# A change to a kernel

A Trainium2 kernel in raw Bass. Each change is traced through the code before it is run; then its result is given, and at the end why.

## The inputs

From the reference program:

~~~python
D_MODEL = 2048
BATCH = 1
SEQ = 256
DEPTH = 1
CHUNK = 64
N_MIXERS = 3
HEAD_DIM = 64
ROPE_THETA = 10000.0
MAX_START_FRAME = 4096
RMS_EPS = 1e-6
SUBLN_EPS = 1e-5
MASK_VALUE = -1e30
SWA_WINDOW = 128
SWA_WINDOW_CHUNKS = SWA_WINDOW // CHUNK
SWA_Q_HEADS = D_MODEL // HEAD_DIM
SWA_KV_HEADS = 8
SWA_GROUP = SWA_Q_HEADS // SWA_KV_HEADS
DIFF_HEADS = D_MODEL // (2 * HEAD_DIM)
DIFF_Q_BLOCK = 128
RWKV_HEAD = 64
RWKV_HEADS = D_MODEL // RWKV_HEAD
RWKV_DECAY_LORA = 96
RWKV_AAA_LORA = 96
RWKV_GATE_LORA = 256
RWKV_LNX_EPS = 64e-5
FFN_HIDDEN = ((8 * D_MODEL // 3 + 255) // 256) * 256
N_SWA_LAYERS = (DEPTH + N_MIXERS - 1) // N_MIXERS
N_DIFF_LAYERS = (DEPTH + N_MIXERS - 2) // N_MIXERS
N_RWKV_LAYERS = DEPTH // N_MIXERS
kernel_name = "hybrid_swa_diff_rwkv7_adaln_sandwich"
~~~

The reference program's inputs, by name, type and shape:

~~~text
x: float32 [1, 256, 2048]
c: float32 [1, 2048]
positions: int32 [1, 256]
mod_w: float32 [1, 2048, 12288]
mod_b: float32 [1, 12288]
norm_g: float32 [1, 4, 2048]
ffn_w_in: float32 [1, 2048, 11264]
ffn_w_out: float32 [1, 5632, 2048]
swa_w_qkv: float32 [1, 2048, 3072]
swa_w_o: float32 [1, 2048, 2048]
swa_sinks: float32 [1, 32]
diff_w_qkv: float32 [0, 2048, 6144]
diff_w_o: float32 [0, 2048, 2048]
diff_lambda: float32 [0, 4, 64]
diff_subln_g: float32 [0, 128]
rwkv_mu: float32 [0, 6, 2048]
rwkv_w_rkv: float32 [0, 3, 2048, 2048]
rwkv_w_o: float32 [0, 2048, 2048]
rwkv_w0: float32 [0, 2048]
rwkv_w1: float32 [0, 2048, 96]
rwkv_w2: float32 [0, 96, 2048]
rwkv_a0: float32 [0, 2048]
rwkv_a1: float32 [0, 2048, 96]
rwkv_a2: float32 [0, 96, 2048]
rwkv_g1: float32 [0, 2048, 256]
rwkv_g2: float32 [0, 256, 2048]
rwkv_k_k: float32 [0, 2048]
rwkv_k_a: float32 [0, 2048]
rwkv_r_k: float32 [0, 32, 64]
rwkv_lnx_g: float32 [0, 2048]
rwkv_lnx_b: float32 [0, 2048]
~~~

## The kernel

This version passes the check below. Parts that the changes do not touch are left out, as marked.

~~~python
from contextlib import ExitStack
import concourse.bass as bass
from concourse import mybir
P = 128
F32 = mybir.dt.float32
F32R = mybir.dt.float32r
I32 = mybir.dt.int32
ACT = mybir.ActivationFunctionType
ALU = mybir.AluOpType
AX = mybir.AxisListType
D = 2048
T = 256
HB = T // P
KT = D // P
N = 512
NB = D // N
# ... lines 17 to 19 left out
QH = D // HD
KVH = 8
KVW = KVH * HD
F = 5632
FB = F // N
FT = F // P
SCALE = float(HD) ** -0.5
RMS_EPS = 1e-6
WP = 4
WRING = 4
SRING = 2
MHALF = D // 2
# ... lines 32 to 36 left out
G_F2 = G_F1 + 2 * WP * FB
SH_M, SC_M, GT_M, SH_F, SC_F, GT_F = (NB * n for n in range(6))
# ... lines 39 to 41 left out
def after(q, s, n=1):
    return q + (s + n) // 4, (s + n) % 4
def build(nc, x, crow, cT, mod_h, pos, invf, mod_w, modbT, gT, w_qkv, w_o, sinks, w_in, w_out, out):
    with ExitStack() as ctx:
# ... lines 46 to 49 left out
        raw = sb("raw", [P, WRING, WP, N])
        whi = sb("whi", [P, SRING, WP, N], F32R)
        wlo = sb("wlo", [P, SRING, WP, N], F32R)
        mbase = (nc.sbuf_base + 31) // 32 * 32
        mraw = sb("mraw", [P, MRING, MHALF])
        whi_m, wlo_m = (nc.alloc_sbuf_tensor_at(n, [P, WP, N], F32R, offset=mbase + u * WP * N * 4)[:, :, :]
                        for u, n in enumerate(("whi_m", "wlo_m")))
        cb = sb("cb", [P, D])
# ... lines 58 to 76 left out
        ssq = sb("ssq", [P, HB, NB])
        stat = sb("stat", [P, 16])
# ... lines 79 to 85 left out
        ctx.enter_context(nc.sbuf_tensor("arena", [P, 80 * 256], F32))
        def at(name, kb, shape, dt=F32):
            return nc.alloc_sbuf_tensor_at(name, shape, dt, offset=base + int(kb * 1024))
        x0 = at("x0", 32, [P, HB, D])
        nT = at("nT", 48, [P, KT, T])
        posi = at("posi", 72, [P, HB], I32)
        posf = at("posf", 73, [P, HB])
        freq = at("freq", 73.5, [P, HALF])
        ccol = at("ccol", 64, [P, KT])
        ccz = at("ccz", 78, [P, KT, 32])
        gacc = at("gacc", 67, [P, 2, N])
        graw = [at(f"graw{s}", 8 * s, [P, GP * N])[:, :] for s in range(GRING)]
        oThi = at("oThi", 0, [P, KT, T], F32R)
        oTlo = at("oTlo", 16, [P, KT, T], F32R)
        qs = at("qs", 32, [P, HB, N])
        qs0 = at("qs0", 70, [P, HB, N])
        q1a, q1b, q1c = (at(f"q1{e}", kb, [P, HB, N]) for e, kb in (("a", 74), ("b", 32), ("c", 36)))
        qr = at("qr", 36, [P, HB, N])
        rtmp = at("rtmp", 40, [P, HB, N])
        kr = at("kr", 44, [P, HB, KVW])
        gacc2 = at("gacc2", 44, [P, 2, N])
        qT = at("qT", 48, [P, 4, 4, CHUNK])
        kT = at("kT", 52, [P, 4, T])
        vr = at("vr", 56, [P, HB, KVW])
        vS = at("vS", 60, [P, KVW])
        pS = at("pS", 62, [P, 2, 2, 4, P])
# ... lines 112 to 117 stand in the diff
        x1 = at("x1", 48, [P, HB, D])
        grow = at("grow", 64, [P, D])
        diag1 = at("diag1", 72, [P, 8, P])
        junk = at("junk", 76, [P, N])
        hf = at("hf", 76, [P, 2, 4 * P])
        nq3 = at("nq3", 72, [P, 4, T])
        guT = at("guT", 0, [P, FT, T])
        diag3 = at("diag3", 44, [P, 8, P])
        sg = at("sg", 72, [P, HB, N])
        gu = at("gu", 76, [P, HB, N])
        ps = ctx.enter_context(nc.psum_tensor("ps", [P, 8, N], F32))
        def gated(b, e):
            k = 16 + 2 * (NB * b + e)
            return guT[:, k:k + 2].rearrange("p k t -> p (k t)")
        w_loaded = [sem(f"w_loaded{s}") for s in range(WRING)]
        hi_done, lo_half, lo_done = sem("hi_done"), sem("lo_half"), sem("lo_done")
        pe_done = sem("pe_done")
        m_loaded = [sem(f"m_loaded{s}") for s in range(MRING)]
        g_loaded = [sem(f"g_loaded{s}") for s in range(GRING)]
        gate_loaded = [sem(f"gate_loaded{s}") for s in range(2)]
        late_loaded = [sem(f"late_loaded{s}") for s in range(4)]
        acc_step = sem("acc_step")
        cz_zero, g_step, g_evac, reduced, mod_added = (
            sem(n) for n in ("cz_zero", "g_step", "g_evac", "reduced", "mod_added"))
        cb_in, g_in, gain_in, cb_pe = sem("cb_in"), sem("g_in"), sem("gain_in"), sem("cb_pe")
# ... lines 143 to 157 left out
            sem(n) for n in ("sc_pe", "rmax", "m_ready", "es_sum", "es_done"))
        p_exp, den_sum, r_ready, p_act = (
            sem(n) for n in ("p_exp", "den_sum", "r_ready", "p_act"))
        pt_pe, pt_act = sem("pt_pe"), sem("pt_act")
        pv_pe, oThi_done, oT_ready = sem("pv_pe"), sem("oThi_done"), sem("oT_ready")
        vc, diag_done, diag_pe, grow_done = sem("vc"), sem("diag_done"), sem("diag_pe"), sem("grow_done")
        ysq, ychain, yms, yrs, z_done = sem("ysq"), sem("ychain"), sem("yms"), sem("yrs"), sem("z_done")
        x1_done, x1sq, n2_act, n2_dve, n2_pe, hf2_act = (sem(n) for n in ("x1_done", "x1sq", "n2_act", "n2_dve", "n2_pe", "hf2_act"))
        hf2, hhi2, h2_ready, a2 = (sem(n) for n in ("hf2", "hhi2", "h2_ready", "a2"))
        nq_done, f3_done, h3_hi, h3_ready = sem("nq_done"), sem("f3_done"), sem("h3_hi"), sem("h3_ready")
        f_half, silu_done, gu_done, gu_pe, guT_done = (
            sem(n) for n in ("f_half", "silu_done", "gu_done", "gu_pe", "guT_done"))
        gk_hi, gk_lo = sem("gk_hi"), sem("gk_lo")
        y2_bank, y2sq, y2sum, y2ms, y2rs, y2_step, y2_gated, y2_diag, y2_pe, y2_act, stored = (
            sem(n) for n in ("y2_bank", "y2sq", "y2sum", "y2ms", "y2rs", "y2_step", "y2_gated", "y2_diag", "y2_pe", "y2_act", "stored"))
        def vector_of(k):
            return MOD_ORDER[k // MPN]
        def done_of(n):
            return MPN * (MOD_ORDER.index(n) if isinstance(n, int) and n < GT_F else n - 8)
        def split_of(q, s):
            g = 4 * q + s if isinstance(q, int) else 0
            if g == 12:
                return whi_g[:, :, :], wlo_g[:, :, :]
            if g in (36, 37):
                e = slice(8 * (g - 36), 8 * (g - 35))
# ... lines 183 to 188 stand in the diff
        def piece_of(j):
            return 2 * (j // 4) + j % 2, j // 2 % 2
        block = ctx.enter_context(nc.Block())
        @block.sync
        def _(sp):
            def load_w(q, s, src, first=False):
                if not first:
                    for done in (hi_done, lo_done):
                        sp.wait_ge(done, 4 * q + s - 3)
                sp.dma_start(raw[:, s], src).then_inc(w_loaded[s], 16)
            def load_g(n, j):
                p = GP * n + j
                if p >= GRING:
                    sp.wait_ge(g_step, p - GRING + 1)
                sp.dma_start(graw[p % GRING], mod_h[n, j]).then_inc(g_loaded[p % GRING], 16)
            def load_m(n, j):
                if not (isinstance(n, int) and n == 4 and j < 4):
                    sp.wait_ge(acc_step, done_of(n) + j - 3)
                f, half = piece_of(j)
                src = mod_w[bass.ds(4 * (n - 4 if isinstance(n, int) and n < 8 else n - 8) + f, 1), :,
                            half * MHALF:(half + 1) * MHALF]
                sp.dma_start(mraw[:, j % 4], src.rearrange("a p k -> p (a k)")).then_inc(m_loaded[j % 4], 16)
            def block_src(w, r, col):
                return w[bass.ds(col, 1), r].rearrange("a p t n -> p (a t) n")
            sp.dma_start(ccol[:, :], cT).then_inc(c_in, 16)
            sp.dma_start(cb[0:1, :], crow).then_inc(cb_in, 16)
            def load_first_w(g):
                load_w(g // 4, g % 4, block_src(w_qkv, g // 4, (NB, 0, NB + 1, 1)[g % 4]), first=g < 4)
# ... lines 217 to 228 left out
            def load_mods(m, count):
                for k in range(m, m + count):
                    load_m(vector_of(k), k % MPN)
            for j in range(GP):
                load_g(0, j)
                load_mods(2 * j, 2)
            load_first_w(0)
            load_first_w(1)
            for c in range(3):
                load_g(c + 1, 0)
                load_mods(8 * c + 8, 2)
                load_g(c + 1, 1)
                load_mods(8 * c + 10, 2)
# ... lines 242 to 245 left out
                load_mods(8 * c + 12, 4)
# ... lines 247 to 250 left out
            load_mods(32, 2)
            load_block(16)
            load_mods(34, 1)
            load_block(17)
            load_mods(35, 2)
            load_block(18)
            load_block(19)
            load_mods(37, 1)
            load_block(20)
            load_block(21)
            load_mods(38, 2)
            load_block(22)
            load_mods(40, 2)
            load_block(23)
            load_mods(42, 2)
            load_block(24)
            load_mods(44, 2)
            load_block(25)
            load_mods(46, 1)
            load_block(26)
            load_mods(47, 3)
            load_block(27)
            load_mods(50, 1)
            load_block(28)
            load_mods(51, 4)
            load_block(29)
            load_mods(55, 2)
            load_block(30)
            load_mods(57, 2)
            load_block(31)
            load_mods(59, 3)
            load_block(32)
            load_mods(62, 2)
            load_block(33)
            load_mods(64, 3)
            load_block(34)
            load_mods(67, 4)
            load_block(35)
            load_mods(71, 2)
            load_block(36)
            load_mods(73, 2)
            load_block(37)
            load_mods(75, 2)
            sp.wait_ge(oT_ready, 8)
            for b in range(HB):
                sp.dma_start(x1[:, b], x[b * P:(b + 1) * P, :]).then_inc(x1_in, 16)
            load_block(38)
            load_mods(77, 2)
            load_block(39)
            load_mods(79, 1)
            for g in range(40, 48):
                load_block(g)
            sp.wait_ge(pe_done, 41)
            load_mods(80, 4)
            load_block(48)
            load_mods(84, 2)
            load_block(49)
            load_mods(86, 2)
# ... lines 309 to 317 stand in the diff
                for u in range(2):
                    for s in range(4):
                        col = FB + i if u == 0 else i + 1
                        load_w(11 + 2 * i + u, s, block_src(w_in, s, col))
                        if with_mod:
                            for j in F_MOD[4 * u + s]:
                                load_m(GT_F - 2 + i, j)
            with sp.Fori(2, 6) as i:
                f1_ahead(i, True)
            with sp.Fori(6, FB - 1) as i:
                f1_ahead(i, False)
            for s in range(4):
                load_w(11 + 2 * (FB - 1), s, block_src(w_in, s, 2 * FB - 1))
            with sp.Fori(0, FT // 4) as i:
                for s in range(4):
                    src = w_out.rearrange("(k s p) (a n) -> s p k a n", p=P, s=4, n=N)[s][:, bass.ds(i, 1)]
                    load_w(G_F2 // 4 + i, s, src)
            for b, e, done, count in ((0, 0, y2_step, 1), (0, 1, y2_step, 2), (0, 2, y2_step, 3), (0, 3, y2_act, 1),
                                      (1, 0, y2_step, 4), (1, 1, y2_step, 5), (1, 2, y2_step, 6), (1, 3, y2_act, 2)):
                sp.wait_ge(done, count)
                cs = slice(e * N, (e + 1) * N)
                sp.dma_start(out[b * P:(b + 1) * P, cs], x1[:, b, cs]).then_inc(stored, 16)
            sp.wait_ge(stored, 16 * NB * HB)
        @block.scalar
        def _(act):
            A = nc.scalar.activation
            def hi(q, s):
                act.wait_ge(w_loaded[s], 16 * (q + 1))
                g = 4 * q + s
                if not isinstance(g, int):
                    act.wait_ge(pe_done, g - 1)
                elif g >= SRING:
                    act.wait_ge(pe_done, PE_FREES.get(g, g - 1))
                if isinstance(g, int) and g == 12:
                    act.wait_ge(g_step, 15)
                if isinstance(g, int) and g == 40:
                    act.wait_ge(acc_step, MPN * 10)
                A(split_of(q, s)[0], raw[:, s], ACT.Copy).then_inc(hi_done, 1)
# ... lines 356 to 364 left out
            for e in range(NB):
# ... lines 366 to 368 left out
            for b in range(HB):
                A(nT[:, 8 * b:8 * b + 8].rearrange("p k t -> p (k t)"), x0[:, b], ACT.Square,
                  accum_out=ssq[:, b, 0:1]).then_inc(xsq, 1)
# ... lines 372 to 402 left out
            hi(0, 0)
            for c in range(4):
# ... lines 405 to 408 left out
                hi(c, 1)
# ... lines 410 to 413 left out
                if c < 3:
                    hi(c, 2)
                    hi(c, 3)
                    q1_part(c, 0)
                    sums_out(c + 1)
                    hi(c + 1, 0)
# ... lines 420 to 458 left out
            def hi_of(g):
                hi(g // 4, g % 4)
# ... lines 461 to 521 left out
            def square_y(w):
                for b in range(HB):
# ... lines 524 to 526 left out
                    A(junk[:, :], y[:, b, w * N:(w + 1) * N], ACT.Square,
                      accum_out=ssq[:, b, w:w + 1]).then_inc(ysq, 1)
# ... lines 529 to 565 left out
            def squares_y3(b):
                half_ready(half_done, 9, 9, b)
                A(y[:, b, 3 * N:], ps[:, b], ACT.Square, accum_out=ssq[:, b, 3:4]).then_inc(ysq, 1)
            def squares_x1(b):
                for e in range(4):
                    cs = slice(e * N, (e + 1) * N)
                    act.wait_ge(x1_done, 4 * b + e + 1)
                    A(y[:, b, cs], x1[:, b, cs], ACT.Square, accum_out=ssq[:, b, e:e + 1]).then_inc(x1sq, 1)
# ... lines 574 to 588 left out
                    act.wait_ge(hf2_act, MOD_ACT.index(n) + 1)
                act.wait_ge(pe_done, 39 + r // 2)
                A(hThi[:, 4 * r:4 * r + 4, b * P:(b + 1) * P],
                  hf[:, n % 2].rearrange("p (k t) -> p k t", t=P), ACT.Copy).then_inc(hhi2, 1)
            def nq_out(b):
                act.wait_ge(n2_pe, 4 * b + 4)
                A(nq3[:, :, b * P:(b + 1) * P], ps[:, H2_BANKS[4 * b + 3]].rearrange("p (k t) -> p k t", t=P),
                  ACT.Copy).then_inc(nq_done, 1)
            hi(10, 0)
            squares_y3(0)
            hi(10, 1)
            squares_x1(0)
            hi(10, 2)
            h2_mod_act(1)
            h2_hi(0)
            squares_y3(1)
            h2_hi(1)
            h2_mod_act(2)
            h2_hi(2)
            squares_x1(1)
            hi(10, 3)
            act.wait_ge(yrs, 4)
            A(y[:, 1, D // 2:], x1[:, 1, D // 2:], ACT.Copy, scale=rstd[:, 3:4]).then_inc(n2_act, 1)
            nq_out(0)
            h2_hi(4)
            h2_hi(5)
# ... lines 615 to 625 stand in the diff
                A(sg[:, b], ps[:, b], ACT.Silu).then_inc(silu_done, 1)
            hi(13, 2)
            hi(13, 3)
            act.wait_ge(gu_done, 2)
            for b in range(HB):
                act.wait_ge(f_half if b == 0 else pe_done, 55 if b else 3)
                A(sg[:, b], ps[:, 4 + b], ACT.Silu).then_inc(silu_done, 1)
            act.wait_ge(gu_pe, 1)
            A(guT[:, 0:4, 0:P], ps[:, 2].rearrange("p (k t) -> p k t", t=P), ACT.Copy).then_inc(guT_done, 1)
            hi(14, 0)
            def f1(i, tail):
                q = 10 + 2 * i
                for u in range(2):
                    for s in range(4):
                        if tail and u == 1 and s == 3:
                            gk(0, 0)
                        hi(*after(q + u, s))
                        if u == 0 and s == 1:
                            act.wait_ge(gu_pe, 2 * i - 1)
                            A(guT[:, bass.ds(4 * i - 4, 4), 0:P],
                              ps[:, 6].rearrange("p (k t) -> p k t", t=P), ACT.Copy).then_inc(guT_done, 1)
                        if u == 0 and s == 3:
                            act.wait_ge(gu_done, 2 * i)
                            for b in range(HB):
                                half_ready(f_half, 2 * i + 1, q, b)
                                A(sg[:, b], ps[:, b], ACT.Silu).then_inc(silu_done, 1)
                        if tail and u == 1 and s in (0, 2):
                            grow_evac(s // 2, 4, 4)
            def gk(i, s):
                act.wait_ge(pe_done, G_F2 + 4 * i + s - 3)
                if isinstance(i, int) and i == 0 and s == 0:
                    act.wait_ge(guT_done, 2 * (FB - 1))
                A(hThi[:, s], guT[:, bass.ds(4 * i + s, 1)].rearrange("p k t -> p (k t)"),
                  ACT.Copy).then_inc(gk_hi, 1)
            with act.Fori(2, FB - 1) as i:
                f1(i, False)
            f1(FB - 1, True)
            act.wait_ge(gu_pe, 2 * FB - 1)
            A(guT[:, 4 * FB - 4:4 * FB, 0:P], ps[:, 6].rearrange("p (k t) -> p k t", t=P),
              ACT.Copy).then_inc(guT_done, 1)
            q2 = G_F2 // 4
            def f2(i, end=False):
                for s in range(4):
                    if s < 3:
                        gk(i, s + 1)
                        hi(*after(q2 + i, s))
                    elif not end:
                        gk(i + 1, 0)
                        hi(*after(q2 + i, s))
            f2(0)
            with act.Fori(1, FT // 4 - 1) as i:
                f2(i)
            act.wait_ge(guT_done, 2 * FB)
# ... lines 679 to 685 stand in the diff
                if b == 0:
                    act.wait_ge(diag_pe, 8)
                A(diag3[:, b], ident[:, :], ACT.Copy, scale=rstd[:, 4 + b:5 + b]).then_inc(y2_diag, 1)
            def last_column(b):
                act.wait_ge(y2_pe, b + 1)
                A(x1[:, b, 3 * N:], ps[:, b], ACT.Copy).then_inc(y2_act, 1)
            for n in range(NB):
                square_y2(n)
# ... lines 694 to 701 stand in the diff
            V = nc.vector
            def lo(q, s, parts=(0, 1)):
                if 0 in parts:
                    dve.wait_ge(hi_done, 4 * q + s + 1)
                high, low = split_of(q, s)
                for part in parts:
                    k, done = ((slice(0, 2), lo_half), (slice(2, 4), lo_done))[part]
                    V.tensor_tensor(low[:, k], raw[:, s, k], high[:, k].bitcast(F32),
                                    ALU.subtract).then_inc(done, 1)
            def mod(n, j):
                f, half = piece_of(j)
                done = done_of(n)
                dst = modT[:, bass.ds(4 * n + f, 1)]
                dve.wait_ge(m_loaded[j % 4], 16 * (done // 4 + j // 4 + 1))
                if half:
                    dve.wait_ge(acc_step, done + j - 1)
                V.tensor_tensor_reduce(mraw[:, j % 4], mraw[:, j % 4], cb[:, half * MHALF:(half + 1) * MHALF],
                                       1.0, dst if half else mbias[:, bass.ds(4 * n + f, 1)],
                                       ALU.mult, ALU.add, dst).then_inc(acc_step, 1)
            count = [0]
            def link(ins):
                count[0] += 1
                ins.then_inc(setup, 1)
                dve.wait_ge(setup, count[0])
            V.memset(ccz[:, :, :], 0.0).then_inc(cz_zero, 1)
            V.memset(ones[:, :], 1.0)
            V.memset(mhalf[:, :], -0.5).then_inc(consts, 1)
            def lo_of(g):
                lo(g // 4, g % 4)
# ... lines 731 to 737 left out
            V.tensor_scalar(stat[:, 12:14], ssq[:, :, 0], 1.0 / D, RMS_EPS, ALU.mult, ALU.add).then_inc(xms, 1)
            def modulate(c):
                ks = slice(4 * c, 4 * c + 4)
                dve.wait_ge(reduced, c + 1)
                V.tensor_tensor(modT[:, ks], ps[:, 6 + c % 2, 0:4], mbias[:, ks], ALU.add).then_inc(mod_added, 1)
                dve.wait_ge(acc_step, MPN * (c + 1))
                V.scalar_tensor_tensor(acol[:, ks], modT[:, KT + 4 * c:KT + 4 * c + 4], 1.0, gcol[:, 0, ks],
                                       ALU.add, ALU.mult).then_inc(a1, 1)
                dve.wait_ge(a1, c + 1)
                dve.wait_ge(mod_added, c + 1)
                for k in range(4 * c, 4 * c + 4):
                    ins = V.tensor_scalar(nT[:, k], nT[:, k], acol[:, k:k + 1], modT[:, k:k + 1],
                                          ALU.mult, ALU.add)
# ... lines 751 to 755 left out
            def q1_total(b):
# ... lines 757 to 761 left out
                V.tensor_tensor(qs[:, b], q1a[:, b], ps[:, 6 + b], ALU.add).then_inc(q1_sum, 1)
            def rope_parts(n, arrived, count, src, dst):
# ... lines 764 to 768 left out
                V.tensor_tensor(dst.rearrange("p b (h d) -> p b h d", d=HD),
                                src[:].rearrange("p b (h d) -> p b h d", d=HD),
                                ropeC[:].unsqueeze(2).broadcast_to([P, HB, 8, HD]), ALU.mult).then_inc(rope_a, 1)
                for a, b in ((0, HALF), (HALF, 0)):
                    V.tensor_tensor(t4[:, :, :, a:a + HALF], x4[:, :, :, b:b + HALF],
                                    ropeS[:, :, a:a + HALF].unsqueeze(2).broadcast_to([P, HB, 8, HALF]),
                                    ALU.mult).then_inc(rope_b, 1)
# ... lines 776 to 778 left out
                V.tensor_tensor(dst, dst, rtmp[:], ALU.add).then_inc(rope_c, 1)
                yield
            def angles():
                dve.wait_ge(k_in, 48)
                link(V.tensor_copy(posf[:, :], posi[:, :]))
                link(V.tensor_tensor(ropeS[:, :, HALF:], posf[:, :].unsqueeze(2).broadcast_to([P, HB, HALF]),
                                     freq[:, :].unsqueeze(1).broadcast_to([P, HB, HALF]), ALU.mult))
                link(V.tensor_scalar(sinkn[:, :], sinkp[:, :], -1.0, None, ALU.mult))
                turns = ropeC[:, :, HALF:]
                ang, angc = ropeS[:, :, HALF:], ropeC[:, :, 0:HALF]
                link(V.tensor_scalar(angc, ang, 0.0, None, ALU.add))
                for r, shift in ((ang, 0.0), (angc, 0.25)):
                    link(V.tensor_scalar(turns, r, 1.0 / (2.0 * 3.141592653589793), shift, ALU.mult, ALU.add))
                    link(V.tensor_scalar(turns, turns, ROUND, -ROUND, ALU.add, ALU.add))
                    for part in TWO_PI:
                        link(V.scalar_tensor_tensor(r, turns, -part, r, ALU.mult, ALU.add))
                link(V.tensor_scalar(angc, angc, 1.5707963267948966, PI_IN, ALU.add, ALU.min))
# ... lines 796 to 801 left out
            for c in range(4):
                modulate(c)
                lo(c, 0, (0,))
                h_lo(c)
                lo(c, 0, (1,))
# ... lines 807 to 810 left out
                if c == 3:
                    dve.wait_ge(q1_evac, 6)
                    V.tensor_tensor(q1a[:], q1a[:], q1c[:], ALU.add).then_inc(q1_add, 1)
                lo(c, 1)
                if c < 3:
                    mods(8 * c + 10, 2)
                    if c == 2:
                        dve.wait_ge(q1_evac, 4)
                        V.tensor_tensor(q1a[:], q1a[:], q1b[:], ALU.add).then_inc(q1_add, 1)
                    lo(c, 2)
                    lo(c, 3)
                    mods(8 * c + 12, 4)
                if c == 1:
                    dve.wait_ge(sines, 2)
                    V.tensor_copy(ropeC[:, :, HALF:], ropeC[:, :, 0:HALF])
                    V.tensor_scalar(ropeS[:, :, 0:HALF], ropeS[:, :, HALF:], -1.0, None,
                                    ALU.mult).then_inc(tables, 1)
            def max_and_sinks(i, x):
                dve.wait_ge(sc_pe, 2 * i + x + 1)
                if x == 0:
                    s = ps[:, 2:4].rearrange("p u (y w k) -> p u y w k", y=2, w=2)
                    V.tensor_reduce(mx[:, 0, :, 0:2], s[:, :, 0, :, 0:CHUNK], AX.X, ALU.max).then_inc(rmax, 1)
                    V.tensor_reduce(mx[:, 0, :, 2:4], s[:, :, 1], AX.X, ALU.max).then_inc(rmax, 1)
                else:
                    V.tensor_reduce(mx[:, 1], ps[:, 4:6].rearrange("p u (t k) -> p u t k", k=P), AX.X,
                                    ALU.max).then_inc(rmax, 1)
                dve.wait_ge(rmax, 3 * i + 2 + x)
                V.scalar_tensor_tensor(negm[:, x].rearrange("p u t -> p (u t)"),
                                       mx[:, x].rearrange("p u t -> p (u t)"), -SCALE,
                                       sinkn[:, 16 * i + 8 * x:16 * i + 8 * x + 8], ALU.mult,
                                       ALU.min).then_inc(m_ready, 1)
                dve.wait_ge(m_ready, 2 * i + x + 1)
                V.tensor_tensor(esink[:, x].rearrange("p u t -> p (u t)"),
                                negm[:, x].rearrange("p u t -> p (u t)"),
                                sinkp[:, 16 * i + 8 * x:16 * i + 8 * x + 8], ALU.add).then_inc(es_sum, 1)
            def denominator(i, u):
                dve.wait_ge(p_exp, 2 * i + u + 1)
                dve.wait_ge(es_done, 2 * i + u + 1)
                V.tensor_tensor(den[:, u], den[:, u], esink[:, u], ALU.add).then_inc(den_sum, 1)
# ... lines 850 to 858 left out
            def gate_mod(c):
# ... lines 860 to 862 left out
                V.tensor_tensor(modT[:, cols], ps[:, bank, 0:4], mbias[:, cols], ALU.add).then_inc(mod_added, 1)
# ... lines 864 to 872 left out
            lo_of(14)
# ... lines 874 to 876 left out
            lo_of(15)
# ... lines 878 to 880 left out
            lo_of(16)
# ... lines 882 to 884 left out
            lo_of(17)
# ... lines 886 to 890 left out
            lo_of(18)
            mods(36, 2)
            lo_of(19)
# ... lines 894 to 896 left out
            lo_of(20)
# ... lines 898 to 901 left out
            lo_of(21)
# ... lines 903 to 905 left out
            lo_of(22)
            gate_mod(0)
            mods(43, 3)
            lo_of(23)
            oT_lo(1)
            mods(46, 1)
            lo_of(24)
# ... lines 913 to 918 left out
            lo_of(25)
# ... lines 920 to 922 left out
            lo_of(26)
# ... lines 924 to 926 left out
            lo_of(27)
# ... lines 928 to 931 left out
            lo_of(28)
            mods(58, 2)
            lo_of(29)
            denominator(3, 1)
            mods(60, 3)
            lo_of(30)
# ... lines 938 to 940 left out
            lo_of(31)
            mods(67, 2)
            lo_of(32)
            mods(69, 2)
            lo_of(33)
            mods(71, 2)
            lo_of(34)
# ... lines 948 to 950 left out
            V.tensor_tensor(vcol[:, :], modT[:, 2 * KT:3 * KT], gcol[:, 1], ALU.mult).then_inc(vc, 1)
            mods(73, 2)
            lo_of(35)
            mods(75, 2)
            lo_of(36)
            mods(77, 2)
            def gate(cols, count):
                dve.wait_ge(grow_done, count)
                V.tensor_tensor(y[:, :, cols], y[:, :, cols],
                                grow[:, cols].unsqueeze(1).broadcast_to([P, HB, cols.stop - cols.start]),
                                ALU.mult).then_inc(z_done, 1)
            def z_last(b):
                dve.wait_ge(ysq, 7 + b)
                V.tensor_tensor(y[:, b, 3 * N:], ps[:, b], grow[:, 3 * N:], ALU.mult).then_inc(z_done, 1)
            def norm_y(b):
                dve.wait_ge(ysq, 7 + b)
                V.tensor_scalar(stat[:, 6 + b:7 + b], ssq[:, b, 3:4], 1.0 / D, stat[:, 4 + b:5 + b], ALU.mult,
                                ALU.add).then_inc(yms, 1)
            def residual(b):
                dve.wait_ge(z_done, 3 + b)
                dve.wait_ge(yrs, 2 * b + 1)
                for e in range(4):
                    cs = slice(e * N, (e + 1) * N)
                    V.scalar_tensor_tensor(x1[:, b, cs], y[:, b, cs], rstd[:, b:b + 1], x1[:, b, cs], ALU.mult,
                                           ALU.add).then_inc(x1_done, 1)
                if b:
                    h2_lo(2)
                else:
                    lo(10, 1)
                dve.wait_ge(x1sq, 4 * b + 4)
                V.tensor_reduce(stat[:, b:b + 1], ssq[:, b], AX.X, ALU.add).then_inc(ychain, 1)
                dve.wait_ge(ychain, 3 + b)
                V.tensor_scalar(stat[:, 8 + b:9 + b], stat[:, b:b + 1], 1.0 / D, RMS_EPS, ALU.mult,
                                ALU.add).then_inc(yms, 1)
            def norm_x1(b):
                dve.wait_ge(yrs, 2 * b + 2)
                for e in range(2 - b):
                    cs = slice(e * D // 2, (e + 1) * D // 2)
                    V.tensor_scalar(y[:, b, cs], x1[:, b, cs], rstd[:, 2 + b:3 + b], None,
                                    ALU.mult).then_inc(n2_dve, 1)
            def h2_mod(n):
# ... lines 992 to 995 left out
                for t in range(4):
                    k = 4 * r + t
                    ins = V.tensor_scalar(hf[:, n % 2, t * P:(t + 1) * P],
                                          ps[:, H2_BANKS[n], t * P:(t + 1) * P],
                                          acol[:, k:k + 1], modT[:, 3 * KT + k:3 * KT + k + 1],
                                          ALU.mult, ALU.add)
# ... lines 1002 to 1009 left out
            lo_of(37)
# ... lines 1011 to 1014 left out
            lo(9, 2)
            lo(9, 3)
            dve.wait_ge(ysq, 6)
            gate(slice(2 * N, 3 * N), 4)
            V.tensor_reduce(stat[:, 12:14], ssq[:, :, 0:3], AX.X, ALU.add).then_inc(ychain, 1)
            dve.wait_ge(ychain, 1)
            V.tensor_scalar(stat[:, 4:6], stat[:, 12:14], 1.0 / D, RMS_EPS, ALU.mult, ALU.add).then_inc(ychain, 1)
            dve.wait_ge(ychain, 2)
            dve.wait_ge(acc_step, MPN * 10)
            V.scalar_tensor_tensor(acol[:, 0:12], modT[:, 4 * KT:4 * KT + 12], 1.0, gcol[:, 2, 0:12], ALU.add,
                                   ALU.mult).then_inc(a2, 1)
            dve.wait_ge(x1_in, 32)
            dve.wait_ge(a2, 1)
            lo(10, 0)
# ... lines 1029 to 1033 left out
            lo(10, 2, (0,))
            h2_lo(0)
            norm_y(1)
            z_last(1)
            h2_lo(1)
            residual(1)
            lo(10, 2, (1,))
            norm_x1(1)
            lo(10, 3, (0,))
            h2_mod(4)
            lo(10, 3, (1,))
            h2_lo(4)
            h2_mod(5)
            h2_lo(5)
            h2_lo(6)
            def modulate_last():
                dve.wait_ge(acc_step, MPN * 12)
                V.scalar_tensor_tensor(acol[:, 12:16], modT[:, 4 * KT + 12:5 * KT], 1.0, gcol[:, 2, 12:16], ALU.add,
                                       ALU.mult).then_inc(a2, 1)
                dve.wait_ge(nq_done, 2)
                dve.wait_ge(a2, 2)
                for t in range(4):
                    k = 12 + t
                    ins = V.tensor_scalar(nq3[:, t], nq3[:, t], acol[:, k:k + 1], modT[:, 3 * KT + k:3 * KT + k + 1],
                                          ALU.mult, ALU.add)
                ins.then_inc(f3_done, 1)
            def gu_of(i, bank, half, done):
                for b in range(HB):
                    dve.wait_ge(f_half if b == 0 else pe_done, done if b else half)
# ... lines 1063 to 1077 stand in the diff
            lo_of(55)
            dve.wait_ge(gu_pe, 2)
            V.tensor_copy(guT[:, 0:4, P:2 * P], ps[:, 3].rearrange("p (k t) -> p k t", t=P)).then_inc(guT_done, 1)
            lo_of(56)
            gu_of(1, 6, 4, 56)
            def f1(i, with_mod, tail):
                q = 10 + 2 * i
                for u in range(2):
                    for s in range(4):
                        if tail and u == 1 and s == 3:
                            gk_low(0, 0)
                        lo(*after(q + u, s))
                        if u == 0 and s == 1:
                            dve.wait_ge(gu_pe, 2 * i)
                            V.tensor_copy(guT[:, bass.ds(4 * i - 4, 4), P:2 * P],
                                          ps[:, 7].rearrange("p (k t) -> p k t", t=P)).then_inc(guT_done, 1)
                        if with_mod:
                            for j in F_MOD[4 * u + s]:
                                mod(GT_F - 2 + i, j)
                for b in range(HB):
                    if b == 0:
                        dve.wait_ge(f_half, 2 * i + 2)
                    else:
                        dve.wait_ge(pe_done, 4 * (q + 1) + 4)
                    dve.wait_ge(silu_done, 2 * i + b + 1)
                    V.tensor_tensor(gu[:, b], sg[:, b], ps[:, 2 + b], ALU.mult).then_inc(gu_done, 1)
            def gk_low(i, s):
                dve.wait_ge(gk_hi, 4 * i + s + 1)
                V.tensor_tensor(hTlo[:, s], guT[:, bass.ds(4 * i + s, 1)].rearrange("p k t -> p (k t)"),
                                hThi[:, s].bitcast(F32), ALU.subtract).then_inc(gk_lo, 1)
            for i in range(2, 6):
                f1(i, True, False)
            dve.wait_ge(acc_step, MPN * 16)
            dve.wait_ge(diag_done, 2)
            V.tensor_tensor(vcol[:, :], modT[:, 5 * KT:6 * KT], gcol[:, 3], ALU.mult).then_inc(vc, 1)
            with dve.Fori(6, FB - 1) as i:
                f1(i, False, False)
            f1(FB - 1, False, True)
            dve.wait_ge(gu_pe, 2 * FB)
            V.tensor_copy(guT[:, 4 * FB - 4:4 * FB, P:2 * P],
                          ps[:, 7].rearrange("p (k t) -> p k t", t=P)).then_inc(guT_done, 1)
            q2 = G_F2 // 4
            def f2(i, end=False):
                for s in range(4):
                    if s < 3:
                        gk_low(i, s + 1)
                        lo(*after(q2 + i, s))
                    elif not end:
                        gk_low(i + 1, 0)
                        lo(*after(q2 + i, s))
            f2(0)
            with dve.Fori(1, FT // 4 - 1) as i:
                f2(i)
            f2(FT // 4 - 1, end=True)
            def gated_y2(b, *es):
                for e in es:
# ... lines 1134 to 1144 stand in the diff
                dve.wait_ge(y2rs, b + 1)
# ... lines 1146 to 1156 stand in the diff
                out_y2(1, e)
        @block.gpsimd
        def _(pool):
            G = nc.gpsimd
            def inv_root(dst, src, done):
                G.tensor_tensor(dst, src, mhalf[:, :], ALU.pow).then_inc(done, 1)
            G.memset(ident[:, :], 0.0).then_inc(id_zero, 1)
            pool.wait_ge(id_zero, 1)
            G.affine_select(out=ident[:, :], in_=ident[:, :], compare_op=ALU.not_equal, fill=1.0, base=0,
                            pattern=[[-1, P]], channel_multiplier=1).then_inc(id_done, 1)
            pool.wait_ge(consts, 1)
            pool.wait_ge(xms, 1)
            for b in range(HB):
                inv_root(rstd[:, b:b + 1], stat[:, 12 + b:13 + b], xrs)
            def diagonals(dst, rnd):
                G.tensor_tensor(dst[:], ident[:].unsqueeze(1).broadcast_to([P, 8, P]),
                                vcol[:, bass.ds(8 * rnd, 8)].unsqueeze(2).broadcast_to([P, 8, P]),
                                ALU.mult).then_inc(diag_done, 1)
            def load_gate(p):
                if p >= 28:
                    pool.wait_ge(pe_done, p - 4)
                    pool.dma_start(glate[p % 4], mod_h[p // GP, p % GP]).then_inc(late_loaded[p % 4], 16)
                    return
                if p < 18:
                    pool.wait_ge(pe_done, p - 2)
# ... lines 1182 to 1205 left out
            def rstds(n):
                pool.wait_ge(yms, n + 1)
                dst, src = n % 2 * 2 + n // 2, 6 + n % 2 * 2 + n // 2
                inv_root(rstd[:, dst:dst + 1], stat[:, src:src + 1], yrs)
# ... lines 1210 to 1219 left out
            inv_root(rstd[:, 4:5], stat[:, 10:11], y2rs)
            pool.wait_ge(y2ms, 2)
            inv_root(rstd[:, 5:6], stat[:, 11:12], y2rs)
        @block.tensor
        def _(pe):
# ... lines 1225 to 1231 left out
            def three(dst, hi, lo, q, s, n, start, stop):
                high, low = split_of(q, s)
                mm(dst, hi, high[:, n], start=start, stop=False)
                mm(dst, hi, low[:, n], start=False, stop=False)
                return mm(dst, lo, high[:, n], start=False, stop=stop)
            def project(q, s, hT, lT, bank, half_sig, bank_free=None, slot=None, halves=(0, 1), ends=(0, 3),
                        tiles=range(WP)):
                r = s if slot is None else slot
                for b in halves:
                    if s == ends[0] and bank_free is not None:
                        pe.wait_ge(bank_free[0], bank_free[1] + b)
                    for t in tiles:
                        if b == halves[0] and t % 2 == 0:
                            split_ready(q, r, t // 2)
                        k = WP * s + t
                        last = three(ps[:, bank + b], hT[:, k, b * P:(b + 1) * P], lT[:, k, b * P:(b + 1) * P],
                                     q, r, t, s == ends[0] and t == 0, s == ends[1] and t == WP - 1)
                    if s == ends[1] and b == 0:
                        last.then_inc(half_sig, 1)
                if 1 in halves and WP - 1 in tiles:
# ... lines 1252 to 1292 left out
            for e in range(NB):
# ... lines 1294 to 1308 left out
            def last_q(c, b):
# ... lines 1310 to 1313 left out
                for t in range(WP):
                    if b == 0 and t % 2 == 0:
                        split_ready(c, 3, t // 2)
                    k = WP * c + t
                    last = three(ps[:, 6 + (b if c == 3 else c % 2)], hThi[:, k, b * P:(b + 1) * P],
                                 hTlo[:, k, b * P:(b + 1) * P], c, 3, t, t == 0, t == WP - 1)
# ... lines 1320 to 1399 left out
            def o_block(g, halves=(0, 1), ends=(0, 3), tiles=range(WP)):
# ... lines 1401 to 1513 left out
            def gu_turn(i, bank=6):
                for b in range(HB):
                    pe.wait_ge(gu_done, 2 * (i - 1) + b + 1)
                    for t in range(4):
                        last = turn(ps[:, bank + b, t * P:(t + 1) * P], gu[:, b, t * P:(t + 1) * P])
# ... lines 1519 to 1552 left out
            def f2(i, first, end):
# ... lines 1554 to 1556 left out
                def part(s, b):
                    tok = slice(b * P, (b + 1) * P)
                    for n in range(NB):
                        if b == 0 and n % 2 == 0:
                            split_ready(G_F2 // 4 + i, s, n // 2)
# ... lines 1562 to 1569 left out
                        last = three(ps[:, 4 * b + n], hThi[:, s, tok], hTlo[:, s, tok], G_F2 // 4 + i, s, n,
                                     first and s == 0, end and s == 3)
                        if end and s == 3:
                            last.then_inc(y2_bank, 1)
                    return last
                for s in range(2 if end else 4):
                    hidden_ready(s)
                    for b in range(HB):
                        last = part(s, b)
                    last.then_inc(pe_done, 1)
                if end:
                    for s in (2, 3):
                        hidden_ready(s)
                    for b in range(HB):
                        for s in (2, 3):
                            part(s, b)
            f2(0, True, False)
            with pe.Fori(1, FT // 4 - 1) as i:
                f2(i, False, False)
            f2(FT // 4 - 1, False, True)
            for b in range(HB):
                if b == 0:
                    pe.wait_ge(y2_gated, NB)
                    pe.wait_ge(y2sq, 2)
                mm(ps[:, b], ident[:, :], x1[:, b, 3 * N:], start=True, stop=False)
                pe.wait_ge(y2_diag, b + 1)
                pe.wait_ge(y2_gated, NB * (b + 1))
                mm(ps[:, b], diag3[:, b], gated(b, 3), start=False, stop=True).then_inc(y2_pe, 1)
SETUP_ANGLES = 17
# ... lines 1599 to 1605 stand in the diff
X_BANKS = (0, 1, 2, 3, 4, 5, 0, 1)
F_MOD = [(0, 1), (2,), (3,), (4, 5), (6,), (7,), (), ()]
H2_BANKS = [4, 5, 6, 7, 4, 5, 6, 7]
MOD_DVE, MOD_ACT = (0, 4, 5), (1, 2, 6)
def kernel(**inputs):
    import numpy as np
    import concourse.bacc as bacc
    from concourse import mybir as mb
    from concourse.bass_utils import run_bass_kernel_spmd as run
    def cols(a):
        return np.ascontiguousarray(a.reshape(-1, P).T)
    def blocks(w):
        a = np.asarray(w)[0]
        a = a.reshape(KT // WP, WP, P, a.shape[1] // N, N).transpose(3, 0, 2, 1, 4)
        return np.ascontiguousarray(a)
    x = np.ascontiguousarray(inputs["x"])[0]
    gains = np.stack([cols(inputs["norm_g"][0, n]) for n in range(4)], axis=1)
    power = np.arange(0, HD, 2, dtype=np.float32) / np.float32(HD)
    invf = (np.float32(1.0) / np.power(np.float32(10000.0), power)).astype(np.float32)
    heads = np.arange(QH).reshape(4, 2, 4).transpose(0, 2, 1).reshape(-1)
    rows = (heads[:, None] * HD + np.arange(HD)).reshape(-1)
    sinks = np.asarray(inputs["swa_sinks"])[0].reshape(4, 2, 2, 2).transpose(3, 0, 1, 2)
    sinks = np.broadcast_to(sinks[:, None, :, None, :, None], (2, CHUNK, 4, 2, 2, 2, 2)).reshape(P, 2 * QH)
    w_qkv = np.array(inputs["swa_w_qkv"])
    w_qkv[..., :D] = w_qkv[..., rows]
    w_o = np.asarray(inputs["swa_w_o"])[:, rows]
    arrays = {
        "x": x,
        "crow": np.ascontiguousarray(np.asarray(inputs["c"]).reshape(1, D)),
        "cT": cols(inputs["c"][0]),
        "mod_h": np.concatenate([np.asarray(inputs["mod_w"])[0][:, a:a + D].reshape(GP, 4, P, 4, N)
                                 .transpose(3, 0, 2, 1, 4).reshape(4, GP, P, 4 * N) for a in (0, 2 * D)]),
        "pos": np.ascontiguousarray(np.asarray(inputs["positions"])[0].reshape(HB, P).T),
        "invf": np.ascontiguousarray(np.broadcast_to(invf, (P, HALF))),
        "mod_w": np.concatenate([np.asarray(inputs["mod_w"])[0][:, a:b].T.reshape(-1, P, D)
                                 for a, b in ((D, 2 * D), (3 * D, 6 * D))]),
# ... lines 1642 to 1654 left out
    args.append(nc.dram_tensor("out_0", (T, D), mb.dt.float32, kind="ExternalOutput").ap())
    build(nc, *args)
    r = run(nc, [feed], core_ids=[0])
    return r.results[0]["out_0"].reshape(1, T, D)
~~~

## The check

Each version is built for the chip and then run in the instruction-level simulator with its race detector on. The run must end, and the outputs must be finite and agree with the reference within bounds. A version can fail by a data race, a semaphore race, a deadlock, NaN or inf, wrong values, a read of memory that it has not written, or a refusal by the build. The simulator fills memory that was never written with NaN and refuses most reads of bytes that still belong to an earlier tile.

## Change 1, to the kernel above

~~~diff
--- before.py
+++ after.py
@@ -112,6 +112,8 @@
         pT = at("pT", 70, [P, 2, 2, N])
         whi_g = at("whi_g", 0, [P, WP, N], F32R)
         wlo_g = at("wlo_g", 16, [P, WP, N], F32R)
+        whi_end = at("whi_end", 0, [P, WP, N], F32R)
+        wlo_end = at("wlo_end", 8, [P, WP, N], F32R)
         whi_in = at("whi_in", 0, [P, 2, WP, N], F32R)
         wlo_in = at("wlo_in", 16, [P, 2, WP, N], F32R)
         y = at("y", 32, [P, HB, D])
@@ -183,6 +185,8 @@
                 return [t[:, e].rearrange("p (w a) t -> p w (a t)", w=WP) for t in (hThi, hTlo)]
             if g == 40:
                 return whi_m, wlo_m
+            if g == G_F2 + FT - 1:
+                return whi_end[:, :, :], wlo_end[:, :, :]
             if g in (41, 42, 43):
                 return ((whi[:, 0], wlo[:, 0]), (whi[:, 1], wlo[:, 1]), (whi_in[:, 0], wlo_in[:, 0]))[g - 41]
             return whi[:, s % 2], wlo[:, s % 2]
@@ -309,9 +313,9 @@
             load_block(50)
             load_mods(88, 3)
             load_block(51)
-            load_mods(91, 2)
+            load_mods(91, 3)
             load_block(52)
-            load_mods(93, 3)
+            load_mods(94, 2)
             for g in range(53, 60):
                 load_block(g)
             def f1_ahead(i, with_mod):
@@ -615,11 +619,10 @@
             h2_mod_act(6)
             h2_hi(6)
             nq_out(1)
-            for g in range(44, 52):
+            for g in range(44, 53):
                 hi(g // 4, g % 4)
             act.wait_ge(f3_done, 1)
             A(hThi[:, 12:16], nq3[:, :, :], ACT.Copy).then_inc(h3_hi, 1)
-            hi(13, 0)
             hi(13, 1)
             for b in range(HB):
                 act.wait_ge(f_half if b == 0 else pe_done, 53 if b else 1)
@@ -679,7 +682,8 @@
             f2(FT // 4 - 1, end=True)
             def square_y2(n):
                 act.wait_ge(y2_bank, n + 1)
-                A(guT[:, 2 * n:2 * n + 2].rearrange("p k t -> p (k t)"), ps[:, n], ACT.Square,
+                squares = (sg, gu)[n // 2][:, n % 2] if n < NB else guT[:, 24 + 2 * n:26 + 2 * n].rearrange("p k t -> p (k t)")
+                A(squares, ps[:, n], ACT.Square,
                   accum_out=ssq[:, n // NB, n % NB:n % NB + 1]).then_inc(y2sq, 1)
             def scale_diagonal(b):
                 act.wait_ge(y2rs, b + 1)
@@ -694,8 +698,8 @@
             scale_diagonal(0)
             for n in range(NB, HB * NB):
                 square_y2(n)
+            scale_diagonal(1)
             last_column(0)
-            scale_diagonal(1)
             last_column(1)
         @block.vector
         def _(dve):
@@ -1063,15 +1067,15 @@
                     dve.wait_ge(silu_done, 2 * i + b + 1)
                     V.tensor_tensor(gu[:, b], sg[:, b], ps[:, bank + b], ALU.mult).then_inc(gu_done, 1)
             for g, m, count in ((44, 80, 2), (45, 82, 2), (46, 84, 2), (47, 86, 2), (48, 88, 3), (49, 91, 2),
-                                (50, 93, 3)):
+                                (50, 93, 2), (51, 95, 1)):
                 lo_of(g)
                 mods(m, count)
             modulate_last()
-            lo_of(51)
+            lo(13, 0, (0,))
             dve.wait_ge(h3_hi, 1)
             V.tensor_tensor(hTlo[:, 12:16], nq3[:, :, :], hThi[:, 12:16].bitcast(F32),
                             ALU.subtract).then_inc(h3_ready, 1)
-            lo_of(52)
+            lo(13, 0, (1,))
             lo_of(53)
             lo_of(54)
             gu_of(0, 2, 2, 54)
@@ -1134,11 +1138,16 @@
                     dve.wait_ge(y2sq, NB * b + e + 1)
                     V.tensor_tensor(gated(b, e), ps[:, NB * b + e], grow[:, e * N:(e + 1) * N],
                                     ALU.mult).then_inc(y2_gated, 1)
+            def part_y2(b):
+                dve.wait_ge(y2sq, NB * b + 3)
+                V.tensor_reduce(stat[:, 2 + b:3 + b], ssq[:, b, 0:3], AX.X, ALU.add).then_inc(y2sum, 1)
+                dve.wait_ge(y2sum, 2 * b + 1)
+                V.tensor_scalar(stat[:, 12 + b:13 + b], stat[:, 2 + b:3 + b], 1.0 / D, RMS_EPS, ALU.mult,
+                                ALU.add).then_inc(y2sum, 1)
             def mean_y2(b):
                 dve.wait_ge(y2sq, NB * (b + 1))
-                V.tensor_reduce(stat[:, 2 + b:3 + b], ssq[:, b], AX.X, ALU.add).then_inc(y2sum, 1)
-                dve.wait_ge(y2sum, b + 1)
-                V.tensor_scalar(stat[:, 10 + b:11 + b], stat[:, 2 + b:3 + b], 1.0 / D, RMS_EPS, ALU.mult,
+                dve.wait_ge(y2sum, 2 * b + 2)
+                V.tensor_scalar(stat[:, 10 + b:11 + b], ssq[:, b, 3:4], 1.0 / D, stat[:, 12 + b:13 + b], ALU.mult,
                                 ALU.add).then_inc(y2ms, 1)
             def out_y2(b, e):
                 cs = slice(e * N, (e + 1) * N)
@@ -1146,11 +1155,15 @@
                 dve.wait_ge(y2_gated, GATED_ORDER.index((b, e)) + 1)
                 V.scalar_tensor_tensor(x1[:, b, cs], gated(b, e), rstd[:, 4 + b:5 + b], x1[:, b, cs], ALU.mult,
                                        ALU.add).then_inc(y2_step, 1)
-            gated_y2(0, 0, 1, 2, 3)
+            gated_y2(0, 0, 1, 2)
+            part_y2(0)
             mean_y2(0)
+            gated_y2(0, 3)
             for e in range(3):
                 out_y2(0, e)
-            gated_y2(1, 0, 1, 2)
+            gated_y2(1, 0, 1)
+            part_y2(1)
+            gated_y2(1, 2)
             mean_y2(1)
             gated_y2(1, 3)
             for e in range(3):
@@ -1599,7 +1612,7 @@
 MOD_ORDER = [4, 5, 6, 7, 12, 13, 14, 16, 17, 18, 15, 19]
 F_FIRST = [(0, 0), (0, 1), (0, 2), (1, 0), (1, 1), (1, 2), (2, 0), (2, 1), (2, 2), (3, 0), (3, 1), (3, 2)]
 F_FIRST += [(0, 3), (1, 3), (2, 3), (3, 3)]
-PE_FREES = {12: 8, 14: 11, 36: 24, 37: 24, 38: 35, 39: 36, 40: 35, 41: 37, 42: 38, 43: 40, 44: 42, 45: 43}
+PE_FREES = {12: 8, 14: 11, 36: 24, 37: 24, 38: 35, 39: 36, 40: 35, 41: 37, 42: 38, 43: 40, 44: 42, 45: 43, G_F2 + FT - 1: G_F2 + FT - 4}
 WO_ORDER = [(0, 0), (0, 1), (1, 0), (1, 1), (0, 2), (1, 2), (2, 0), (0, 3), (1, 3)]
 WO_ORDER += [(2, 1), (2, 2), (2, 3), (3, 0), (3, 1), (3, 2), (3, 3)]
 GATED_ORDER = [(0, 0), (0, 1), (0, 2), (0, 3), (1, 0), (1, 1), (1, 2), (1, 3)]
~~~

### Trace

1. Hunks in order.
- a. New arena views `whi_end` (0 to 8 KiB) and `wlo_end` (8 to 16 KiB), F32R, [P, 4, 512] = 8192 bytes each.
- b. `split_of` returns them for g == G_F2 + FT - 1.
- c. SP: `load_mods(91, 3)`, `load_mods(94, 2)` replace (91, 2), (93, 3).
- d. ACT: `hi` runs g = 44..52 before the `f3_done` wait; the separate `hi(13, 0)` goes.
- e. ACT `square_y2` output moves to `sg`/`gu` (n < 4) and `guT[:, 24+2n:26+2n]` (n ≥ 4).
- f. ACT: `scale_diagonal(1)` precedes `last_column(0)`.
- g. DVE: mods (50, 93, 2), (51, 95, 1); `lo(13, 0)` is split around the `h3_hi` wait.
- h. DVE: new `part_y2` (`stat` 2+b, 12+b, `y2sum`), new `mean_y2`, tail reordered.
- i. `PE_FREES` gains G_F2+FT-1 : G_F2+FT-4.

2. Numbers. FB = 11, FT = 44. SP loads F1 up to q = 11 + 2·10 = 31, so G_F2 // 4 = 32, G_F2 = 128. The new g is 171 (q = 42, s = 3), and `PE_FREES[171]` = 168. It is reached with integer q on all three engines: `f2(FT // 4 - 1, end=True)` gives `after(42, 2)` = (42, 3), and PE calls `three(..., G_F2 // 4 + i, s, ...)` with i = 10.

3. What do `whi_end`/`wlo_end` overlay? `guT` at 0, 1 KiB per k, so k = 0..15. ACT reads these in `gk(0..3, s)`, DVE in `gk_low`. ACT's `hi(42, 3)` waits `pe_done >= 168`, that is PE finished g = 167 (i = 9, s = 3). That group calls `hidden_ready(s)`, whose body is left out; by its position it consumes `gk_lo` of k = 39, long after k = 15 on both in-order queues. DVE's `lo(42, 3)` writes `wlo_end` after `hi_done >= 172`. PE reads after `split_ready`. Each part of both views is written under its name before its read. The earlier wait (168 instead of 170) is safe because no ring slot is overwritten. SP needs no slot release after 171. Closed.

4. Does anything overwrite 0 to 16 KiB while PE reads it? In the end phase PE does part(2,0), part(3,0), part(2,1), part(3,1); `y2_bank` 1..4 fire in part(3,0), while part(3,1) still reads `whi_end`. The old squares into `guT[:, 2n:2n+2]` would have collided; hunk e moves them. `gated(b, e)` uses k = 16..31, outside. Squares n = 4..7 use k = 32..39, disjoint from `gated`; their last readers are `gk`/`gk_low` of k ≤ 39, behind `y2_bank >= 5`. `diag3` is 44 to 48 KiB. No overlap.

5. Squares n = 0..3 into `sg[:, 0]`, `sg[:, 1]`, `gu[:, 0]`, `gu[:, 1]`, each [P, 512], matching `ps[:, n]`. Last reader of `sg` is DVE's `gu` product, last reader of `gu` is PE's `gu_turn`. `y2_bank` is raised by matmuls after those transposes in PE order, and the Trainium skill, "TensorE: Matmul & The Clock Gate", states that matmuls start and end in program order. `gu_turn` waits `gu_done`, which follows the `sg` read. Ordered by `act.wait_ge(y2_bank, n + 1)`.

6. Mods ring (c, g). Vector position 10 starts at k = 80 (n = 15, done_of = MPN·10 = 80, MPN = 8), position 11 at 88 (n = 19). Load k waits `acc_step >= k - 3`, so mod k−4 done. Loads still cover 80..95 once: 88-90, 91-93, 94-95. `load_block(g)` waits `hi_done`, `lo_done >= g - 3` if it wraps `load_w` (body left out).
- After block 51: load 93 needs mod 89, done after `lo_of(48)`. Block 48 is loaded earlier. Fine.
- Block 52 needs lo(48). Load 94 needs mod 90 (after lo 48), load 95 needs mod 91 (after lo 49).
- DVE: lo(50), mods 93, 94; lo(51), mod 95; `modulate_last` waits `acc_step >= 96`, its own count. `dve.wait_ge(acc_step, done + j - 1)` unaffected. No cycle.

7. ACT `hi(52)` before `h3_hi`. It waits `w_loaded[0] >= 16·14` and `pe_done >= 51` (52 not in `PE_FREES`): PE must finish g = 44..50 without `h3_ready`. Before the change `hi(51)` waited `pe_done >= 50` ahead of `h3_hi`, so groups 44..49 need no h3. `F_FIRST` lists twelve entries with second index 0..2, then (0,3)..(3,3); the k = 12..15 tiles (index 3) are the last four. G_F1 = 128 − 88 = 40, so 16 entries cover g = 40..55, and index-3 entries are g = 52..55. This agrees with the Silu wait `pe_done >= 53` for (0,3). Groups 50 and 51 thus need no h3; the PE lines themselves are left out. Group 50 needs lo(50), which DVE gives before mods 93. Closes.

8. DVE: `modulate_last` waits `nq_done >= 2`, issued by ACT before `hi(44)`. `lo_of(51)` now precedes it and needs `hi(51)`, needing `pe_done >= 50`, needing lo(49): earlier. Then `f3_done`, then `lo(13, 0, (0,))` waits `hi_done >= 53`; `hi(52)` needs only step 7's items and load 52. ACT then passes `f3_done`, raises `h3_hi`; DVE proceeds. `lo_half` and `lo_done` each still rise once per group in order. Part (1,) skips the wait but follows part 0 on the queue. `wlo[:, 0]` slot reuse is covered by `pe_done >= 51` through `hi_done`. No deadlock.

9. Tail statistics. `part_y2(0)`: `y2sq >= 3`, reduce of `ssq[:, 0, 0:3]`, `y2sum` 1, wait 1, `stat[:, 12]` = s/D + eps, `y2sum` 2. `mean_y2(0)`: `y2sq >= 4`, `y2sum >= 2`, `ssq[0,3]/D + stat12`. b = 1: `y2sq >= 7`, `y2sum` 3, wait 3, 4; mean waits 8 and 4. The value equals the old mean. The Trainium skill, "VectorE: DVE Perf Modes", warns that same-engine scalar reads need a semaphore; the `y2sum` waits supply it. ACT writing `ssq[:, b, 3]` during the reduce touches another word. `stat[:, 12:14]` earlier users are behind `ychain` waits.

10. `y2_gated` order stays (0,0..3), (1,0), (1,1), (1,2), (1,3), matching `GATED_ORDER`. Each `gated_y2` reads bank 4b+e after `y2sq` for that bank, so ACT and DVE never share a bank. While DVE does `gated_y2(0,3)`, ACT is on banks 4+.

11. Hunk f. `scale_diagonal(1)` waits `y2rs >= 2`: pool needs `y2ms >= 2`, DVE `mean_y2(1)` needs `y2sq >= 8` (already issued), `out_y2(0, e)` needs `y2rs >= 1`. None needs `y2_act`. PE b = 0 needs `y2_diag >= 1`, `y2_gated >= 4`; b = 1 writes bank 1 after `y2sq >= 2` and `y2_gated >= 4`, while `last_column(0)` reads bank 0. Different banks, no cycle. `y2_diag` and `y2_act` counts keep their order.

12. Weighing. No fault follows from the printed lines. The riskiest new access is the write of `whi_end` over `guT` k 0..7, closed by `act.wait_ge(pe_done, PE_FREES.get(g, g - 1))` at 168; next is `hi(52)` needing `pe_done >= 51`, closed by the `F_FIRST` order. The forecast is a pass.

Verdict before the run: it passes the check (chance of passing: 85 in 100).

### Result

The version passed the check. It also gave the right result on a Trainium2 chip.

## Why change 1 passed

A near version failed with a data race:

~~~text
RaceCondition: Single-core race (core 0)
READ(whi_end_86) without proper synchronization with prior op WRITE(guT_97) which is Activation instruction #528, but this READ is only synchronized with Activation instructions through #527.
Prior Instruction I-1710 : ACT Activation wait:S[y2_bank]>=1 out=[dt.float32@guT_97_set:[[11264, 128], [1, 512]], dt.float32@ssq_set:[[8, 128], [1, 1]]] in=[dt.float32@ps_set:[[4096, 128], [1, 512]], 0, 1, 0] func=ActivationFunctionType.Square  update:S[y2sq]++1
[cut]
~~~

From that version to this one:

~~~diff
--- before.py
+++ after.py
@@ -683,5 +683,6 @@
             def square_y2(n):
                 act.wait_ge(y2_bank, n + 1)
-                A(guT[:, 2 * n:2 * n + 2].rearrange("p k t -> p (k t)"), ps[:, n], ACT.Square,
+                squares = (sg, gu)[n // 2][:, n % 2] if n < NB else guT[:, 24 + 2 * n:26 + 2 * n].rearrange("p k t -> p (k t)")
+                A(squares, ps[:, n], ACT.Square,
                   accum_out=ssq[:, n // NB, n % NB:n % NB + 1]).then_inc(y2sq, 1)
             def scale_diagonal(b):
~~~

The exposed place is the arena's first 16 KiB. For g = 171, `split_of` returns `whi_end` (0 to 8 KiB) and `wlo_end` (8 to 16 KiB), which overlay `guT` k = 0..15. In the last `f2`, PE runs part(2,0), part(3,0), part(2,1), part(3,1). `y2_bank` reaches 1..4 inside part(3,0), and part(3,1) still reads these views. The rule comes from the code and the message: `act.wait_ge(y2_bank, n + 1)` does not order a write against PE's later reads, so behind this wait the squares of n = 0..3 must land elsewhere.

The `squares = ...` line does that: `sg`/`gu` for n < 4 and `guT` k = 32..39 for n = 4..7, clear of `gated` (k = 16..31).

The near version kept `guT[:, 2 * n:2 * n + 2]`. Its message names I-1710, the Square behind `y2_bank>=1`, so n = 0, writing 512 elements over k = 0, 1, which is `whi_end[:, 0]`. The reader is not named; it is likely the first matmul of part(3,1). On a chip this could replace weights with squares (not run).

The same line was safe before the change: g = 171 used `whi[:, 1]` and `wlo[:, 1]`, and k = 0..15 had no reader left.

The trace in hindsight. Step 4 decided it: it saw that part(3,1) reads `whi_end` after `y2_bank` 1..4 and that the old squares "would have collided", which the near version's message confirms. Step 12 ranked the `pe_done` wait at 168 as riskiest, though the failure shown lies in step 4's overlap.

Steps 3 (`hidden_ready`, `split_ready`), 6 (`load_block`, MPN = 8) and 7 (the PE lines using `F_FIRST`) rested on left-out lines. The pass settles these doubts: no deadlock from `hi` of g = 52 ahead of `h3_hi`, and no race reported on `whi_end`.

To carry over. When a new buffer is laid over arena bytes that seemed dead, list every later writer of those bytes, scratch outputs of `accum_out` activations included. Check each writer's wait against the new buffer's last read, not its first.
